# A change to a kernel

A Trainium2 kernel in raw Bass. Each change is traced through the code before it is run; then its result is given, and at the end why.

## The inputs

From the reference program:

~~~python
D_MODEL = 1024
BATCH = 1
SEQ = 1024
DEPTH = 1
CHUNK = 64
Q_BLOCK = 128
SB_HEADS = 8
SB_HEAD_DIM = D_MODEL // SB_HEADS
SB_WIDTH = SB_HEADS * SB_HEAD_DIM
RET_HEADS = 4
RET_KEY_DIM = D_MODEL // RET_HEADS
RET_VAL_DIM = D_MODEL // RET_HEADS
RET_QK_WIDTH = RET_HEADS * RET_KEY_DIM
RET_WIDTH = RET_HEADS * RET_VAL_DIM
ROPE_BASE = 10000.0
EPS = 1e-6
SPLIT_SIZES = (SB_WIDTH, SB_WIDTH, SB_WIDTH, SB_WIDTH,
               RET_QK_WIDTH, RET_QK_WIDTH, RET_WIDTH, RET_WIDTH,
               D_MODEL, D_MODEL)
IN_COLS = sum(SPLIT_SIZES)
SPLIT_POINTS = tuple(int(v) for v in np.cumsum(SPLIT_SIZES)[:-1])
N_META = 16
D_MIX = D_MODEL
GLA_HEADS = 4
GLA_DK = D_MIX // 4 // GLA_HEADS
GLA_DV = D_MIX // 2 // GLA_HEADS
GLA_RANK = 16
GLA_TAU = 16.0
GLA_CHUNK = 64
GLA_PAD = GLA_CHUNK - N_META
SWA_HEADS = 8
SWA_KV_HEADS = 2
SWA_GROUP = SWA_HEADS // SWA_KV_HEADS
SWA_HD = D_MIX // 2 // SWA_HEADS
SWA_WINDOW = 128
SWA_BLOCK = 128
ROPE_DIM = SWA_HD // 4
def setup_inputs(seed=0):
    out = dict(first_inputs(seed))
    for name, value in second_inputs(seed + 1).items():
        if name != "x":
            out[name + "_2"] = value
    return out
def setup_inputs(seed=0):
    import zlib
    import numpy as np
    out = dict(_drawn_inputs(seed))
    spreads = {}
    factors = {'b_merge': 8.0,
     'sb_q_gain': 8.0,
     'sb_k_gain': 8.0,
     'ret_out_gain': 2.82,
     'norm_mix_w_2': 3.441,
     'b_gate_2': 3.183,
     'gla_norm_w_2': 6.839,
     'sinks_2': 64.0,
     'norm_ff_w_2': 10.416,
     'final_norm_w_2': 8.049}
    for name, (base, spread) in spreads.items():
        noise = np.random.default_rng([zlib.crc32(name.encode()), seed]).standard_normal(out[name].shape)
        drawn = base * np.exp(spread * noise) if base else spread * noise
        out[name] = __import__('jax').numpy.asarray(drawn.astype(out[name].dtype))
    for name, factor in factors.items():
        out[name] = (out[name] * factor).astype(out[name].dtype)
    return out
~~~

## The kernel

This version passes the check below. Parts that the changes do not touch are left out, as marked.

~~~python
import numpy as np
import concourse.bass as bass
from concourse import mybir
from contextlib import ExitStack
SEQ, DM = 1024, 1024
P = 128
KT = DM // P
TT = SEQ // P
HALF = 512
BC = 256
META = 16
NT = SEQ + META
# ... lines 13 to 18 left out
def shape_tables():
# ... lines 20 to 23 left out
    tabs = {"rcos": np.cos(ang).astype(f), "rsin": np.sin(ang).astype(f)}
# ... lines 25 to 55 left out
def build(nc, x, norm_gain, w_in, b_merge, sb_q_gain, sb_k_gain, ret_out_gain, w_branch_sb, w_branch_ret, w_out,
# ... lines 57 to 62 left out
    def at(name, shape, dt=f32, off=None):
        size = int(np.prod(shape[1:])) * 4
        o = cur[0] if off is None else off
        t = nc.alloc_sbuf_tensor_at(name, shape, dt, offset=o)
        if off is None:
            cur[0] += size
        return t
# ... lines 70 to 85 left out
    work_at = cur[0]
# ... lines 87 to 93 left out
    KB = 1024
    region = work_at - 64 * KB
    PWR = [at(f"pw_raw{s}", [P, KT, BC], off=region + (64 + 28 * s) * KB) for s in range(2)]
    PWL = [at(f"pw_lo{s}", [P, KT, BC], f32r, off=region + (64 + 28 * s) * KB) for s in range(2)]
    PSR = [at(f"ps_raw{s}", [P, 3, 4, P], off=region + (72 + 28 * s) * KB) for s in range(2)]
    PSL = [at(f"ps_lo{s}", [P, 3, 4, P], f32r, off=region + (72 + 28 * s) * KB) for s in range(2)]
    PWH = [at(f"pw_hi{s}", [P, 7, 4, P], f32r, off=region + (78 + 28 * s) * KB) for s in range(2)]
    T_HI_AT, T_LO_AT = {1: 8, 2: 0, 3: 32, 4: 48}, {1: 24, 2: 16, 3: 40, 4: 56}
    T_hi = {m: at(f"t{m}_hi", [P, 4, HALF], f32r, off=region + T_HI_AT[m] * KB) for m in (1, 2, 3, 4)}
    T_lo = {m: at(f"t{m}_lo", [P, 4, HALF], f32r, off=region + T_LO_AT[m] * KB) for m in (1, 2, 3, 4)}
    T_raw = {m: at(f"t{m}_raw", [P, 4, HALF], off=region + T_LO_AT[m] * KB) for m in (1, 2, 3, 4)}
    B_first = at("first_tokens", [P, KT, HALF], off=region + 48 * KB)
    XJ = at("x_squared", [P, DM], off=region + 32 * KB)
    PQ = [at(f"proj_sq{q}", [P, HALF], off=nb_at + (1 + q) * HALF * 4) for q in range(3)]
    PC = [at(f"proj_out{q}", [P, HALF], off=region + (120 + 2 * q) * KB) for q in range(6)]
    X0 = [at(f"x_in{t}", [P, DM], off=region + (92 + 4 * t if t < 4 else 4 * t - 16) * KB) for t in range(TT)]
    rows = at("rows", [32, P], off=region + 112 * KB)
    GN = at("gain_first", [P, DM], off=region + 108 * KB)
    X0S = [at(f"x_scaled{u}", [P, DM], off=region + (116 + 4 * u) * KB) for u in range(4)]
    pos[0] = work_at
    XT = [work(f"xt{u}", [P, DM]) for u in range(4)]
    XS = [work(f"xs{u}", [P, DM]) for u in range(4)]
    G1 = work("g1", [P, DM])
    pos[0] = work_at
    Q = work("q", [P, 2, SEQ])
    K = work("k", [P, 2, SEQ])
    V = work("v", [P, TT, BC])
    L = [work(f"l{u}", [P, SEQ]) for u in range(2)]
    R = [work(f"r{u}", [P, SEQ]) for u in range(2)]
    C = [work(f"c{u}", [P, SEQ]) for u in range(2)]
    WT = [work(f"wt{u}", [P, TT, 2 * P]) for u in range(2)]
    stage = [work(f"stage{u}", [P, HALF]) for u in range(2)]
    causal = work("causal", [P, P])
    pos[0] = work_at
    S_hi = work("s_hi", [P, KT, SEQ], f32r)
    S_lo = work("s_lo", [P, KT, SEQ], f32r)
    PA = at("gated_first", [P, KT, NT], off=a_at + KT * NT * 4)
    RQ = [at("rq0", [P, 2, SEQ], off=a_at), at("rq1", [P, 2, SEQ], off=work_at)]
    RK = [at("rk0", [P, 2, SEQ], off=a_at + 8 * KB), at("rk1", [P, 2, SEQ], off=work_at + 8 * KB)]
    rcos = at("rcos", [P, SEQ], off=a_at + 16 * KB)
    rsin = at("rsin", [P, SEQ], off=a_at + 20 * KB)
    RT = [at(f"rt{u}", [P, HALF], off=a_at + (24 + 2 * u) * KB) for u in range(4)]
    RV = [at("rv0", [P, TT, BC], off=out_at + 24 * KB), at("rv1", [P, TT, BC], off=work_at + 24 * KB)]
    decay = [at(f"decay{h}", [P, SEQ], off=o) for h, o in enumerate((out_at + 16 * KB, work_at + 64 * KB, work_at + 40 * KB))]
    decay.append(decay[1])
    RG = [at("rg", [P, 2, SEQ], off=work_at + 32 * KB), at("rg_last", [P, 2, SEQ], off=a_at)]
    AT = [at(f"at{u}", [P, SEQ], off=work_at + (56 + 4 * u) * KB) for u in range(2)]
    pos[0] = work_at + 64 * 1024
    XB = [work(f"xb{u}", [P, 2, BC]) for u in range(2)]
    pos[0] = work_at
    SQ = work("sq", [P, 4, SEQ])
    SK = work("sk", [P, 2, NT])
    SV = work("sv", [P, TT, 2, 192])
    SVM = work("svm", [META, 2, 192])
    pcos = work("pcos", [P, NT])
    psin = work("psin", [P, NT])
    rot = work("rot", [P, P])
    dup = work("dup", [P, 2, P])
    window = work("window", [P, KEYS])
    sinks = work("sinks", [P, 8])
    sbuf_at = pos[0]
    SS = [work(f"ss{u}", [P, 4, KEYS]) for u in range(3)]
    SKR = at("skr", [P, NT], off=sbuf_at)
    PR = [work(f"pr{u}", [P, HALF]) for u in range(2)]
    SM = work("sm", [P, 3, 4, 4])
    KMT = work("kmt", [META, P])
    KMR = work("kmr", [P, META])
    PT = [[at(f"pt{u}{c}", [P, HALF], off=out_at + (3 * u + c) * HALF * 4) for c in range(3)] for u in range(2)]
    pos[0] = work_at
# ... lines 163 to 183 left out
    pos[0] = work_at
# ... lines 185 to 190 left out
    with ctx:
# ... lines 192 to 200 left out
        const_in, const_ok = sem("constants_in"), sem("constants_ok")
# ... lines 202 to 238 left out
        MIX_GROUPS = (slice(4, 8), slice(0, 2), slice(2, 4))
        class LateNorm:
# ... lines 241 to 244 left out
            def parts(self, t):
                if t < 0:
                    return (XT[0][0:META, :], XT[1][0:META, :], stats[0:META, 24:25],
                            bank[4][:, 0:KT * META].rearrange("p (k c) -> p k c", c=META), slice(0, META))
                return (X1[:, t, :], XS[t % 4][:, :], stats[:, 16 + t:17 + t],
                        wide(4 + 2 * (t % 2)).rearrange("p (k c) -> p k c", c=P), slice(META + t * P, META + (t + 1) * P))
            def act_stat(self, act, t):
                src, scr, st, _, _ = self.parts(t)
# ... lines 253 to 256 left out
                act.activation(scr, src, ACT.Square, accum_out=st)
                act.drain()
                act.activation(st, st, ACT.Ln, scale=1.0 / DM, bias=self.eps)
                act.drain()
# ... lines 261 to 278 left out
            def dve_scale(self, dve, t):
                src, scr, st, _, _ = self.parts(t)
                dve.wait_ge(self.rstd, self.m + t + 1)
                dve.scalar_tensor_tensor(scr, src, st, G1[0:src.shape[0], :], ALU.mult, ALU.mult).then_inc(self.scaled, 1)
            def dve_lo(self, dve, t):
                _, _, _, turned, c = self.parts(t)
                dve.wait_ge(self.hi, self.m + t + 1)
                dve.tensor_tensor(A_lo[:, :, c], turned, A_hi[:, :, c].bitcast(f32), ALU.subtract).then_inc(self.lo, 1)
            def dve(self, dve, add, next_weights):
# ... lines 288 to 291 left out
                for j in range(5):
                    if j == 1:
                        next_weights()
                    if j < 4:
                        add(j)
# ... lines 297 to 325 left out
        def load_block(sp, n, s, src):
            sp.wait_ge(gp_done, 4 * n + 4)
            w = src.shape[-1]
            sp.dma_start(W_raw[s][:, :, 0:w], src).then_inc(w_loaded[s], 16)
# ... lines 330 to 332 left out
        def split_lo(dve, n, s):
            dve.wait_ge(w_hi, n + 1)
            dve.tensor_tensor(W_lo[s][:, :, :], W_raw[s][:, :, :], W_hi[s][:, :, :].bitcast(f32), ALU.subtract).then_inc(w_lo, 1)
# ... lines 336 to 358 left out
        class HeadNorm:
            def __init__(self, name):
                self.sq, self.ss, self.rs = sem(name + "_squared"), sem(name + "_summed"), sem(name + "_rstd")
            def act_square(self, act, src, j):
                act.activation(NB[j][:, :], src, ACT.Square).then_inc(self.sq, 1)
            def act_rstd(self, act, v, j, ss, width, eps):
                act.wait_ge(self.ss, v)
                act.activation(NB[j][:, :], ss, ACT.Ln, scale=1.0 / width, bias=eps)
                act.drain()
# ... lines 368 to 390 left out
        rot_ok = sem("rotated")
        rqk_in, rvd_in = [sem(f"rqk{s}_in") for s in range(2)], [sem(f"rv_and_decay{s}_in") for s in range(2)]
# ... lines 393 to 419 left out
        spec = [("q_gain", sb_q_gain[0].rearrange("(r c) -> r c", c=P)), ("k_gain", sb_k_gain[0].rearrange("(r c) -> r c", c=P)),
# ... lines 421 to 424 left out
        for name, a in spec:
# ... lines 426 to 444 left out
        def proj_column(n):
            return BC * (n if n < 12 else n + 4 if n < 28 else n + 8)
        def x_kept(n):
            return by_act, n + 1
        def y_kept(n):
            return by_dve, 7 * n + 1
        def z_kept(n):
            return by_dve, 7 * n + 3
        def v_kept(n):
            return by_dve, 7 * n + 5
        def c_kept(n, j):
            return by_dve, 7 * n + (2, 4, 6, 7)[j]
        def product_read(n, o):
            return (x_kept(n), y_kept(n), c_kept(n, 0), z_kept(n), v_kept(n), c_kept(n, 2), c_kept(n, 3))[o]
        PART = ((0, 0), (1, 1), (1, 0), (0, 1))
        def out_tile(n, j):
            return j if j < 2 else 2 * j - 2 + n % 2
        def turns_before(n):
            return 4 * sum(proj_kind(m) == "turn" for m in range(n))
        def stores_before(n, j):
            return 16 * sum(proj_kind(m) != "turn" and out_tile(m, j) == out_tile(n, j) for m in range(n))
        def tile_free(eng, n, j):
            before = [m for m in range(n) if out_tile(m, j) == out_tile(n, j)]
            if before and proj_kind(before[-1]) == "turn":
                eng.wait_ge(post_done, 32 + turns_before(before[-1]) + j + 1)
            elif before:
                eng.wait_ge(c_stored[out_tile(n, j)], stores_before(n, j))
        @block.sync
        def _(sp):
            sp.dma_start(ident[:, :], tab["ident"]).then_inc(const_in, 16)
            for name, a in spec:
                sp.dma_start(rows[COLS[name]:COLS[name] + a.shape[0], :], a).then_inc(const_in, 16)
            def x_tiles(ts):
                for t in ts:
                    sp.dma_start(X0[t][:, :], x_d[t * P:(t + 1) * P, :]).then_inc(x_in[t % 4], 16)
            def proj_weights(n):
                sp.dma_start(PWR[n % 2][:, :, :], w_in[0].rearrange("(k p) c -> p k c", p=P)[:, :, proj_column(n):proj_column(n) + BC]).then_inc(pw_loaded[n % 2], 16)
            x_tiles(range(2))
            sp.dma_start(GN[:, :], norm_gain[0, :].partition_broadcast(P)).then_inc(own_gain, 16)
            x_tiles(range(2, 4))
            proj_weights(0)
            sp.wait_ge(n1_rstd, 4)
            x_tiles(range(4, 8))
            sp.wait_ge(n1_turned, TT)
            proj_weights(1)
            for n in range(2, NPROJ):
                sp.wait_ge(product_done, 7 * n - 7)
                proj_weights(n)
            def attention_inputs(i):
                sp.dma_start(Q[:, :, :], proj_d[ds(i, 1)].rearrange("a p (c t) -> (a p) c t", c=2)).then_inc(qk_in, 16)
                sp.dma_start(K[:, :, :], proj_d[ds(i + 4, 1)].rearrange("a p (c t) -> (a p) c t", c=2)).then_inc(qk_in, 16)
            def attention_values(i):
                sp.dma_start(V[:, :, :], proj_d[ds(i + 8, 1)].rearrange("a p (t c) -> (a p) t c", c=BC)).then_inc(v_in, 16)
            for q in range(6):
# ... lines 499 to 520 left out
            def head_inputs(h):
                s = h % 2
                sp.dma_start(RQ[s][:, :, :], proj_d[12 + h].rearrange("p (c t) -> p c t", c=2)).then_inc(rqk_in[s], 16)
                sp.dma_start(RK[s][:, :, :], proj_d[16 + h].rearrange("p (c t) -> p c t", c=2)).then_inc(rqk_in[s], 16)
# ... lines 525 to 536 left out
            sp.dma_start(rcos[:, :], tab["rcos"]).then_inc(const_in, 16)
            sp.dma_start(rsin[:, :], tab["rsin"]).then_inc(const_in, 16)
# ... lines 539 to 593 left out
        def _(pool):
# ... lines 595 to 613 left out
                                   PC[out_tile(n, j)][:, :]).then_inc(c_stored[out_tile(n, j)], 16)
            with pool.Fori(0, 4) as i:
                for j in range(4):
                    th, ct = j // 2, j % 2
                    pool.wait_ge(g_raw, 8 * i + (5 + j))
                    pool.dma_start(ms_d[:, ds(2 * i + ct, 1), th * HALF:(th + 1) * HALF].rearrange("p a b -> p (a b)"),
                                   stage[j % 2][:, :]).then_inc(pa_stored[j % 2], 16)
                for u in range(2):
                    pool.wait_ge(pa_stored[u], 32 * i + 32)
                pool.sem_inc(stage_free, 1)
            def gate_again(src, k, j):
                th, ct = j // 2, j % 2
                pool.dma_start(NB[j][:, :], src[:, k + ct, th * HALF:(th + 1) * HALF]).then_inc(mg_in[j], 16)
            pool.wait_ge(gated, 4 * 4 + 4)
            for j in range(4):
                gate_again(ms_d, 0, j)
            for b in range(2):
                for j in range(4):
                    th, ct = j // 2, j % 2
                    pool.wait_ge(kept[j], kept_by(COVER + b))
                    pool.dma_start(mr_d[:, 2 * b + ct, th * HALF:(th + 1) * HALF], stage[j % 2][:, :]).then_inc(pa_stored[j % 2], 16)
            for b in range(3):
                for j in range(4):
                    pool.wait_ge(kept[j], kept_by(B1 + b))
                    gate_again(ms_d, 2 * b + 2, j)
            for u in range(2):
                pool.wait_ge(pa_stored[u], 16 * 12)
            pool.wait_ge(ret_scaled, 16)
            for b in range(4):
                for j in range(4):
                    if b:
                        pool.wait_ge(kept[j], kept_by(B2 + b - 1))
                    if b < 2:
                        gate_again(proj_d[28 + b].rearrange("p (c t) -> p c t", c=2), 0, j)
                    else:
                        gate_again(mr_d, 2 * b - 4, j)
            pool.wait_ge(gp_done, done(L5 - 1, 3))
            pool.dma_start(G1[:, :], norm_mix_w_2[0, :].partition_broadcast(P)).then_inc(late_gain, 16)
            pool.dma_start(XT[0][0:META, :], meta_tokens_2).then_inc(meta_in, 16)
            for dst, src in ((pcos[:, :], tab["pcos"]), (psin[:, :], tab["psin"]), (rot[:, :], tab["rot"]),
                             (dup[:, :, :], tab["dup"].rearrange("g p c -> p g c")), (window[:, :], tab["window"]),
                             (sinks[:, :], sinks_2[0, :].partition_broadcast(P))):
                pool.dma_start(dst, src).then_inc(tables_in, 16)
            with pool.Fori(0, 2) as i:
                for s in range(2):
                    n = L5 + 2 * i + s
                    for j in range(4):
                        pool.wait_ge(kept[(j + 2) % 4], n + 1 + j // 2)
                        pool.dma_start(XB[j % 2][:, :, :], x_d[2 * j * P:(2 * j + 2) * P, ds(i * (2 * BC) + s * BC, BC)]
                                       .rearrange("(a p) c -> p a c", p=P)).then_inc(xb_in[j % 2], 16)
            for j in range(4):
                pool.wait_ge(kept[j], kept_by(L5 + 3))
            pool.dma_start(x1_d.rearrange("(t p) d -> p t d", p=P), X1[:, :, :]).then_inc(x1_saved, 16)
            pool.wait_ge(n2.lo, TT + 1)
# ... lines 668 to 670 left out
            for dst, src in ((wgu[:, :], w_gate_up_2[0]), (lvl[:, :, :], tab["levels"]), (restart[:, :], tab["restart"])):
                pool.dma_start(dst, src).then_inc(tables_in, 16)
# ... lines 673 to 685 left out
        def _(act):
            act.preload_act_table_set(LOG_EXP)
            def x_stat(t):
                act.wait_ge(x_in[t % 4], 16 * (t // 4) + 16)
                act.activation(XJ[:, :], X0[t][:, :], ACT.Square, accum_out=stats[:, t:t + 1])
                act.drain()
                act.activation(stats[:, t:t + 1], stats[:, t:t + 1], ACT.Ln, scale=1.0 / DM, bias=1e-6)
                act.drain()
                act.activation(stats[:, t:t + 1], stats[:, t:t + 1], ACT.Exp, scale=-0.5).then_inc(n1_rstd, 1)
            def x_keep(t):
# ... lines 696 to 698 left out
                c = slice((t % 4) * P, (t % 4 + 1) * P)
# ... lines 700 to 744 left out
            def proj_second(n, j):
                kind, e = proj_kind(n), 4 * n + j
                if kind == "norm":
                    act.wait_ge(post_done, e + 1)
                    act.activation(PQ[e % 3][:, :], bank[4 + j], ACT.Ln, scale=1.0 / 128, bias=1e-6)
                    act.drain()
# ... lines 751 to 796 left out
            def half_hi(n, s, h):
                k = slice(4 * h, 4 * h + 4)
# ... lines 799 to 804 left out
            def sb_pair(i, n):
                def softplus_terms(S, between=None):
# ... lines 807 to 812 left out
                    act.drain()
# ... lines 814 to 846 left out
                act.drain()
# ... lines 848 to 897 left out
            for h in range(4):
                head_raw(h, 0)
                head_raw(h, 1)
                if h:
                    head_rstd(h - 1)
                if h == 0:
                    split_hi(act, B2, 0)
                if h == 1:
                    split_hi(act, B2 + 1, 1)
                if h == 3:
                    act.drain()
                    head_squares(h, (0, 1))
                    second_hi(0)
                    second_hi(1)
                head_raw(h, 2)
                act.drain()
                head_squares(h, (2, 3) if h == 3 else range(4))
            second_hi(2)
            second_hi(3)
            head_rstd(3)
            for k in range(4, 8):
                second_hi(k)
            def merged_hi(i):
                for j in range(4):
                    act.wait_ge(kept[j], kept_by(B2 + i))
                for k in range(2 * i, 2 * i + 2):
                    act.activation(A_hi[:, k, META:NT], PA[:, k, META:NT], ACT.Copy).then_inc(m_hi, 1)
            for i in range(3):
                split_hi(act, B2 + 2 + i, i % 2)
                merged_hi(i)
            for j in range(4):
                th, ct = j // 2, j % 2
                t = slice(META + th * HALF, META + (th + 1) * HALF)
                act.wait_ge(kept[j], kept_by(B2 + 3))
                act.activation(A_hi[:, 6 + ct, t], PA[:, 6 + ct, t], ACT.Copy).then_inc(m_hi, 1)
            for b in range(1, 4):
                split_hi(act, L5 + b, b % 2)
            n2.act(act, lambda: split_hi(act, L6, 0))
            act.wait_ge(sv_zero, 2)
            for b in range(2):
                n = L6 + b
                split_hi(act, n + 1, (b + 1) % 2)
                for j in range(4):
                    act.wait_ge(gp_done, done(n, j))
                    act.activation(NB[j][:, :], bank[j], ACT.Copy, scale=0.125).then_inc(q_raw, 1)
            n = L6 + 2
            split_hi(act, n + 1, 1)
            act.wait_ge(extra, 1)
            act.activation(SVM[:, :, 64:128], bank[7][0:META, P:BC].rearrange("p (g d) -> p g d", g=2), ACT.Copy).then_inc(sv_ok, 1)
            act.activation(KMT[:, :], bank[7][0:META, 0:P], ACT.Copy).then_inc(km_ok, 1)
            for j in range(4):
                act.wait_ge(gp_done, done(n, j))
                act.activation(NB[j][:, :], bank[j], ACT.Copy).then_inc(kept[j] if j % 2 else q_raw, 1)
                if j == 1:
                    act.wait_ge(km_turned, 1)
                    act.activation(KMR[:, :], bank[7][:, 0:META], ACT.Copy).then_inc(km_raw, 1)
            for h in range(2):
# ... lines 955 to 995 left out
            for m, (c, lo, hi) in enumerate(pieces):
# ... lines 997 to 1000 left out
                act.drain()
                act.activation(GB[:, c, lo:hi], GB[:, c, lo:hi], ACT.Ln, bias=1.0).then_inc(gx_l, 1)
            def level_exp(p, v):
                act.wait_ge(ge_sub, 9 * p + v + 1)
                act.activation(GE[:, :], GE[:, :], ACT.Abs)
                act.drain()
# ... lines 1007 to 1023 left out
            def silu_mix_gates(g):
                act.drain()
# ... lines 1026 to 1077 left out
            def ff_turn(i, last):
                n = L8 + 8 * i
                for b in range(4):
                    split_hi(act, n + b + 1, (b + 1) % 2)
                    for j in range(4):
# ... lines 1083 to 1085 left out
                        act.drain()
# ... lines 1087 to 1093 left out
            for t in range(TT):
# ... lines 1095 to 1099 left out
                act.drain()
                act.activation(stats[:, t:t + 1], stats[:, t:t + 1], ACT.Ln, scale=1.0 / DM, bias=1e-5)
                act.drain()
                act.activation(stats[:, t:t + 1], stats[:, t:t + 1], ACT.Exp, scale=-0.5).then_inc(fin_rstd, 1)
        @block.vector
        def _(dve):
# ... lines 1106 to 1111 left out
            dve.drain()
            g = COLS["q_gain"]
            dve.tensor_scalar(cols[:, g:g + 1], cols[:, g:g + 1], P ** -0.5, None, ALU.mult).then_inc(const_ok, 1)
            dve.wait_ge(own_gain, 16)
            def x_scale(t):
# ... lines 1117 to 1119 left out
                dve.scalar_tensor_tensor(X0S[t % 4][:, :], X0[t][:, :], stats[:, t:t + 1], GN[:, :], ALU.mult, ALU.mult).then_inc(n1_scaled, 1)
            def x_lo(t):
                c = slice(META + t * P, META + (t + 1) * P)
                dve.wait_ge(n1_hi, t + 1)
                dve.tensor_tensor(A_lo[:, :, c], x_bank(t), A_hi[:, :, c].bitcast(f32), ALU.subtract).then_inc(n1_lo, 1)
            def proj_sums(n):
# ... lines 1126 to 1130 left out
                dve.tensor_tensor(s3, a11, a21, ALU.subtract)
                dve.drain()
                dve.tensor_tensor(a21, a21, a22, ALU.add)
                dve.drain()
                dve.tensor_tensor(s2, a21, a11, ALU.subtract)
                dve.drain()
                dve.tensor_tensor(s4, a12, s2, ALU.subtract).then_inc(pw_sum, 1)
            def proj_lo(n, first):
# ... lines 1139 to 1142 left out
                for q in (A11, A12, A22) if first else (S2, S3, S1, S4):
                    last = dve.tensor_tensor(lo_part(s, q), raw_part(s, q), PWH[s][:, q, :, :].bitcast(f32), ALU.subtract)
# ... lines 1145 to 1158 left out
            def token_lo(m, v):
                dve.wait_ge(t_hi, v)
                dve.tensor_tensor(T_lo[m][:, :, :], T_raw[m][:, :, :], T_hi[m][:, :, :].bitcast(f32), ALU.subtract).then_inc(t_dve, 1)
            b11, b21 = B_first[:, 0:4, :], B_first[:, 4:8, :]
            dve.wait_ge(n1_hi, TT)
            token_sum(3, T_raw[2][:, :, :], T_raw[1][:, :, :], ALU.subtract)
            dve.wait_ge(t_dve, 1)
            token_sum(2, T_raw[3][:, :, :], b11, ALU.add)
            dve.wait_ge(t_dve, 2)
            token_sum(4, b21, T_raw[2][:, :, :], ALU.subtract)
            dve.wait_ge(t_dve, 3)
            token_lo(2, 2)
            token_sum(1, T_raw[1][:, :, :], b11, ALU.subtract)
# ... lines 1172 to 1174 left out
            def head_scale(n, j):
# ... lines 1176 to 1180 left out
                dve.scalar_tensor_tensor(t, t, cols[:, g:g + 1], PQ[e % 3][:, :], ALU.mult, ALU.mult).then_inc(head_scaled, 1)
            def with_product(n, j, o, src):
                dve.wait_ge(product_done, 7 * n + o + 1)
                return dve.tensor_tensor(PC[out_tile(n, j)][:, :], product_bank(n, o), src, ALU.add)
# ... lines 1185 to 1215 left out
            split_lo(dve, L1, 0)
            def half_lo(n, s, h):
                k = slice(4 * h, 4 * h + 4)
                dve.wait_ge(w_hi, n + 1)
                last = dve.tensor_tensor(W_lo[s][:, k, :], W_raw[s][:, k, :], W_hi[s][:, k, :].bitcast(f32), ALU.subtract)
                if h:
                    last.then_inc(w_lo, 1)
            def sb_pair(i, n):
# ... lines 1224 to 1239 left out
                def suffix_sum(S):
# ... lines 1241 to 1244 left out
                    dve.tensor_tensor_scan(C[S % 2][:, 0:w][:, ::-1], L[S % 2][:, 0:w][:, ::-1], R[S % 2][:, 0:w][:, ::-1], 0.0, ALU.add, ALU.add)
# ... lines 1246 to 1248 left out
                for S in range(16):
# ... lines 1250 to 1252 left out
                    dve.drain()
                    dve.tensor_tensor(C[S % 2][:, 0:w], wide(4 + 2 * (S % 2), w), C[S % 2][:, 0:w], ALU.subtract).then_inc(z_used, 1)
# ... lines 1255 to 1261 left out
                        half_lo(n + 1, 1, S - 3)
                    if S in (12, 13):
                        half_lo(n + 2, 0, S - 12)
                keep_attended(6)
                keep_second(15)
                keep_attended(7)
                dve.drain()
                for j in range(4):
                    dve.sem_inc(kept[j], 2)
                for j in range(4):
                    th, ct = j // 2, j % 2
                    dst = OUT[:, ds(2 * i + ct, 1), th * HALF:(th + 1) * HALF].rearrange("p a b -> p (a b)")
                    dve.wait_ge(e1, 4 * i + j + 1)
                    dve.tensor_tensor(dst, dst, NB[j][:, :], ALU.mult).then_inc(gated, 1)
            with dve.Fori(0, 4) as i:
                sb_pair(i, L1 + 2 * i)
            def branch_low(b, ks):
                for k in ks:
                    dve.wait_ge(s_hi, KT * b + k + 1)
                    dve.tensor_tensor(S_lo[:, k, :], OUT[:, k, :], S_hi[:, k, :].bitcast(f32), ALU.subtract).then_inc(s_lo, 1)
            def merged_lo(v, k, t):
                dve.wait_ge(m_hi, v)
                c = slice(META + t.start, META + t.stop)
                dve.tensor_tensor(A_lo[:, k, c], PA[:, k, c], A_hi[:, k, c].bitcast(f32), ALU.subtract).then_inc(m_lo, 1)
            split_lo(dve, COVER + 1, 1)
            branch_low(0, range(KT))
            split_lo(dve, B1, 0)
            split_lo(dve, B1 + 1, 1)
            def rotate(h, m):
                s, src, th = h % 2, (RQ, RK)[m // 2], m % 2
                dve.wait_ge(rqk_in[s], 32 * (h // 2) + 32)
                c, sn = rcos[:, th * HALF:(th + 1) * HALF], rsin[:, th * HALF:(th + 1) * HALF]
                t1, t2 = src[s][:, 0, th * HALF:(th + 1) * HALF], src[s][:, 1, th * HALF:(th + 1) * HALF]
                dve.tensor_tensor(RT[0][:, :], t1, c, ALU.mult)
                dve.tensor_tensor(RT[1][:, :], t2, sn, ALU.mult)
                dve.tensor_tensor(RT[2][:, :], t1, sn, ALU.mult)
                dve.tensor_tensor(RT[3][:, :], t2, c, ALU.mult)
                dve.drain()
                dve.tensor_tensor(t1, RT[0][:, :], RT[1][:, :], ALU.subtract)
                dve.tensor_tensor(t2, RT[2][:, :], RT[3][:, :], ALU.add).then_inc(rot_ok, 1)
                dve.drain()
            dve.wait_ge(const_in, 16 * (3 + len(spec)))
            for i in range(4):
                n = B1 + i
                for j in range(4):
                    th, ct = j // 2, j % 2
                    dve.wait_ge(gp_done, done(n, j))
                    dve.wait_ge(mg_sig, 4 * i + j + 1)
                    dve.tensor_tensor(PA[:, 2 * i + ct, META + th * HALF:META + (th + 1) * HALF], bank[j], NB[j][:, :], ALU.mult).then_inc(kept[j], 1)
                if i < 2:
                    split_lo(dve, n + 2, i)
                rotate(0, i)
            def head_norm(h):
                for j in range(4):
                    th, ct = j // 2, j % 2
                    o = OUT[:, 2 * h + ct, th * HALF:(th + 1) * HALF]
                    c = COLS["ret_gain"] + 2 * h + ct
                    dve.wait_ge(rn.rs, 2 * h + th + 1)
                    dve.scalar_tensor_tensor(o, o, cols[:, c:c + 1], NB[2 * th][:, :], ALU.mult, ALU.mult).then_inc(ret_scaled, 1)
                dve.wait_ge(rg_in[h // 3], 16 * (h % 3) + 16)
                for j in range(4):
                    th, ct = j // 2, j % 2
                    o = OUT[:, 2 * h + ct, th * HALF:(th + 1) * HALF]
                    dve.wait_ge(ret_scaled, 4 * h + j + 1)
                    dve.tensor_tensor(o, o, RG[h // 3][:, ct, th * HALF:(th + 1) * HALF], ALU.mult).then_inc(ret_kept, 1)
            for h in range(4):
                dve.wait_ge(rvd_in[h % 2], 32 * (h // 2) + 32)
                for kb in range(TT):
                    w = SEQ - P * kb
                    dve.wait_ge(a_done, 8 * h + kb + 1)
                    if kb >= 2 or h:
                        dve.wait_ge(rv_part, 8 * h + kb - 1)
                    dve.tensor_tensor(AT[kb % 2][:, 0:w], wide(4 + 2 * (kb % 2), w), decay[h][:, 0:w], ALU.mult).then_inc(at_ready, 1)
                    if kb < 4 and h < 3:
                        rotate(h + 1, kb)
                    if kb == 5 and h:
                        head_norm(h - 1)
                if h < 2:
                    split_lo(dve, B2 + h, h)
                if h == 3:
                    dve.wait_ge(ret_kept, 12)
                    branch_low(1, range(2))
                dve.wait_ge(rv_part, 8 * h + 8)
                dve.tensor_copy(OUT[:, 2 * h + 1, HALF:SEQ], bank[3]).then_inc(raw_dve, 1)
            branch_low(1, range(2, 6))
            head_norm(3)
            branch_low(1, range(6, 8))
            for i in range(4):
                n = B2 + i
                if i < 3:
                    split_lo(dve, n + 2, i % 2)
                if i:
                    for k in range(2 * i - 2, 2 * i):
                        merged_lo(k + 1, k, slice(0, SEQ))
                for j in range(4):
                    th, ct = j // 2, j % 2
                    dve.wait_ge(gp_done, done(n, j))
                    dve.wait_ge(mg_in[j], 16 * (5 + i))
                    dst = PA[:, 2 * i + ct, META + th * HALF:META + (th + 1) * HALF]
                    dve.tensor_tensor(NB[j][:, :], bank[j], NB[j][:, :], ALU.mult)
                    dve.drain()
                    dve.tensor_tensor(dst, dst, NB[j][:, :], ALU.add).then_inc(kept[j], 1)
                    if i == 3 and j % 2:
                        for c in range(2):
                            merged_lo(7 + 2 * th + c, 6 + c, slice(th * HALF, (th + 1) * HALF))
            def residual_blocks(B, again, norm):
                def add(b, j):
                    dve.wait_ge(gp_done, done(B + b, j))
                    dve.wait_ge(xb_in[j % 2], again + 32 * b + 16 * (j // 2) + 16)
                    dve.tensor_tensor(X1[:, 2 * j:2 * j + 2, b * BC:(b + 1) * BC], bank[j].rearrange("p (a c) -> p a c", a=2),
                                      XB[j % 2][:, :, :], ALU.add).then_inc(kept[j], 1)
                for b in range(3):
                    split_lo(dve, B + b + 1, (b + 1) % 2)
                    for j in range(4):
                        add(b, j)
                norm.dve(dve, lambda j: add(3, j), lambda: split_lo(dve, B + 4, 0))
            residual_blocks(L5, 0, n2)
            dve.wait_ge(tables_in, 16 * 6)
            dve.wait_ge(x1_saved, 16)
            m = 0
            for b in range(3):
                n = L6 + b
                split_lo(dve, n + 1, (b + 1) % 2)
                for j in range(4 if b < 2 else 3):
                    th, ct = j // 2, j % 2
                    if b < 2:
                        lo, hi, dst, kj = META + th * HALF, META + (th + 1) * HALF, SQ[:, 2 * b + ct, th * HALF:(th + 1) * HALF], kept[j]
                    else:
                        lo, hi = ((META, META + HALF), (META + HALF, NT), (0, META))[j]
                        dst, kj = SKR[:, lo:hi], (kept[0], kept[2], extra_kept)[j]
                    w = hi - lo
                    dve.wait_ge(q_rot, m + 1)
                    dve.tensor_tensor(PR[m % 2][:, 0:w], bank[4 + m % 2][:, 0:w], psin[:, lo:hi], ALU.mult)
                    raw = NB[j] if b < 2 else (NB[0], NB[2], KMR)[j]
                    dve.tensor_tensor(dst, raw[:, 0:w], pcos[:, lo:hi], ALU.mult)
                    dve.drain()
                    dve.tensor_tensor(dst, dst, PR[m % 2][:, 0:w], ALU.add).then_inc(kj, 1)
                    m += 1
            def window_front(E):
# ... lines 1401 to 1405 left out
                dve.tensor_tensor(SS[u][:, :, lo:], ps[:, 0:4, lo:KEYS], window[:, lo:].unsqueeze(1).broadcast_to([P, 4, KEYS - lo]), ALU.add).then_inc(s_copied, 1)
                dve.wait_ge(s_copied, E + 1)
                dve.tensor_reduce(SM[:, u, 0, :], SS[u][:, :, lo:], AX.X, ALU.max)
                dve.drain()
                dve.tensor_tensor(SM[:, u, 0, :], SM[:, u, 0, :], sinks[:, 4 * g:4 * g + 4], ALU.max)
                dve.drain()
                dve.tensor_tensor(SM[:, u, 2, :], sinks[:, 4 * g:4 * g + 4], SM[:, u, 0, :], ALU.subtract)
                dve.tensor_scalar(SM[:, u, 0, :], SM[:, u, 0, :], -1.0, None, ALU.mult)
                dve.drain().then_inc(s_max, 1)
            def window_back(E):
# ... lines 1416 to 1418 left out
                dve.tensor_tensor(SM[:, u, 3, :], SM[:, u, 1, :], SM[:, u, 2, :], ALU.add)
                dve.drain()
                dve.reciprocal(SM[:, u, 3, :], SM[:, u, 3, :])
                dve.drain()
                dve.tensor_tensor(SS[u][:, :, lo:], SS[u][:, :, lo:], SM[:, u, 3, :].unsqueeze(2).broadcast_to([P, 4, KEYS - lo]), ALU.mult).then_inc(p_ready, 1)
# ... lines 1424 to 1443 left out
            for b in range(3):
                split_lo(dve, L6 + 4 + b, b % 2)
            dve.tensor_scalar(GD[:, 0:2], cols[:, COLS["gate_b"]:COLS["gate_b"] + 2], -1.0, -CLAMP, ALU.mult, ALU.add)
            dve.wait_ge(tables_in, 16 * 9)
            pieces = [(c, lo, hi) for c in range(2) for lo, hi in ((META, META + HALF), (META + HALF, NT), (0, META))]
            def gate_clamp(m):
                c, lo, hi = pieces[m]
                dve.wait_ge(gx_done, m + 1)
                dve.tensor_scalar(GB[:, c, lo:hi], bank[4 + m % 2][:, 0:hi - lo], cols[:, COLS["gate_b"] + c:COLS["gate_b"] + c + 1], -CLAMP,
                                  ALU.add, ALU.max).then_inc(gx_clamped, 1)
# ... lines 1454 to 1457 left out
            for m, (c, lo, hi) in enumerate(pieces):
# ... lines 1459 to 1461 left out
                dve.tensor_tensor(GB[:, c, lo:hi], GB[:, c, lo:hi], GT[m % 2][:, 0:hi - lo], ALU.add).then_inc(gx_r, 1)
            dve.wait_ge(gx_r, 6)
            for c in range(2):
                dve.tensor_tensor_scan(GE[:, :], restart[:, :], GB[:, c, META:NT], 0.0, ALU.mult, ALU.add)
                dve.tensor_tensor_scan(KEM[:, :], restart[:, 1:1 + META], GB[:, c, 0:META], 0.0, ALU.mult, ALU.add)
                dve.drain()
                dve.tensor_copy(GB[:, c, META:NT], GE[:, :])
                dve.tensor_copy(GB[:, c, 0:META], KEM[:, :])
                dve.drain()
            NL = len(GLA_LEVELS)
            def from_ref(p, w):
                b = GB[:, p, META:NT].rearrange("p (n w) -> p n w", w=2 * w)
                dve.tensor_tensor(GE[:, :].rearrange("p (n w) -> p n w", w=2 * w), b, b[:, :, w - 1:w].broadcast_to([P, SEQ // (2 * w), 2 * w]),
                                  ALU.subtract).then_inc(ge_sub, 1)
            def level_operands(p, v):
# ... lines 1477 to 1481 left out
                dve.tensor_tensor(QE[v % 2][:, :], GQ[:, p, :], GE[:, :], ALU.mult)
                dve.tensor_tensor(KE[v % 2][:, :], GK[:, p, META:NT], GE[:, :], ALU.mult).then_inc(qk_ok, 1)
# ... lines 1484 to 1486 left out
                else:
                    dve.drain().then_inc(ge_sub, 1)
            mixed = []
            def mix_lo(th, g):
                mixed.append((th, g))
                k, c = MIX_GROUPS[g], slice(META + th * HALF, META + (th + 1) * HALF)
                dve.wait_ge(m_hi, 10 + len(mixed))
                dve.tensor_tensor(A_lo[:, k, c], OUT[:, k, th * HALF:(th + 1) * HALF], A_hi[:, k, c].bitcast(f32),
                                  ALU.subtract).then_inc(m_lo, 1)
            from_ref(0, GLA_LEVELS[0])
            split_lo(dve, L6 + 7, 1)
            level_operands(0, 0)
            split_lo(dve, L6 + 8, 0)
            dve.wait_ge(sv_zero, 3)
            for p in range(2):
                for v in range(1, NL - 1):
# ... lines 1503 to 1505 left out
                    if v == 5:
                        split_lo(dve, L6 + 9 + p, (p + 1) % 2)
                dve.wait_ge(ge_exp, 9 * p + NL)
                dve.tensor_tensor(QE[1][:, :], GQ[:, p, :], GE[:, :], ALU.mult)
                dve.tensor_tensor(KEM[:, :], GB[:, p, 0:META], GB[:, p, META - 1:META].broadcast_to([P, META]), ALU.subtract)
                dve.drain()
                b = GB[:, p, META:NT].rearrange("p (n w) -> p n w", w=P)
                dve.tensor_tensor(GE[:, :].rearrange("p (n w) -> p n w", w=P), b, b[:, :, P - 1:P].broadcast_to([P, TT, P]),
                                  ALU.subtract).then_inc(ge_sub, 1)
                level_keep(dve, p, NL - 2)
                dve.wait_ge(ge_exp, 9 * p + NL + 1)
                dve.tensor_tensor(KEM[:, :], GK[:, p, 0:META], KEM[:, :], ALU.mult)
                dve.tensor_tensor(KE[1][:, :], GK[:, p, META:NT], GE[:, :], ALU.mult)
                dve.drain().then_inc(qe_ok2, 1)
# ... lines 1520 to 1522 left out
                for t in range(TT):
# ... lines 1524 to 1528 left out
                    else:
                        dve.scalar_tensor_tensor(GS[t % 2][:, :], GS[(t - 1) % 2][:, :], GD[:, 1 + t:2 + t], bank[2 + t % 2][:, 0:256],
                                                 ALU.mult, ALU.add).then_inc(st_ok, 1)
# ... lines 1532 to 1539 left out
                for j in range(4):
                    dve.wait_ge(gn.rs, 4 * p + j + 1)
                    dve.scalar_tensor_tensor(NB[j][:, :], bank[4 + j], cols[:, COLS["gla_gain"]:COLS["gla_gain"] + 1], NB[j][:, :],
                                             ALU.mult, ALU.mult)
                dve.drain()
                for th in range(2):
                    dve.wait_ge(mg_ok, 1 if p == 0 else 2 + th)
                    for h in range(2):
                        dst = OUT[:, 2 * p + h, th * HALF:(th + 1) * HALF]
                        dve.tensor_tensor(as_gate(p, dst), as_gate(p, NB[2 * h + th][:, :]), mix_gate(p, 2 * th + h), ALU.mult).then_inc(go_kept, 1)
# ... lines 1550 to 1557 left out
            def ff_turn(i, last):
                n = L8 + 8 * i
                for b in range(4):
                    split_lo(dve, n + b + 1, (b + 1) % 2)
                    for j in range(4):
                        th, ct = j // 2, j % 2
                        dve.wait_ge(f_hi, 16 * i + 4 * b + j + 1)
                        dve.tensor_tensor(FS[j % 2][:, :], NB[j][:, :], NB[j][:, :], ALU.mult)
                        dve.drain()
                        dve.tensor_tensor(F_lo[:, 2 * b + ct, th * HALF:(th + 1) * HALF], FS[j % 2][:, :],
                                          F_hi[:, 2 * b + ct, th * HALF:(th + 1) * HALF].bitcast(f32), ALU.subtract).then_inc(kept[j], 1)
                for b in range(4):
                    if not last or b < 3:
                        split_lo(dve, n + 4 + b + 1, (b + 1) % 2)
                    for j in range(4):
                        dve.wait_ge(gp_done, done(n + 4 + b, j))
                        h = X1[:, 2 * j:2 * j + 2, b * BC:(b + 1) * BC]
                        dve.tensor_tensor(h, bank[j].rearrange("p (a c) -> p a c", a=2), h, ALU.add).then_inc(kept[j], 1)
# ... lines 1576 to 1578 left out
            def final_scale(t):
# ... lines 1580 to 1582 left out
                dve.scalar_tensor_tensor(YB[t % 4][:, :], X1[:, t, :], stats[:, t:t + 1], GF[:, :], ALU.mult, ALU.mult).then_inc(fin_ok, 1)
# ... lines 1584 to 1589 left out
        def _(pe):
            pe.wait_ge(const_in, 16 * (1 + len(spec)))
# ... lines 1592 to 1604 left out
            th0, th1 = slice(META, META + HALF), slice(META + HALF, NT)
            all4 = slice(0, HALF)
# ... lines 1607 to 1659 left out
            def sb_pair(i, n):
# ... lines 1661 to 1671 left out
                def turn(S):
# ... lines 1673 to 1677 left out
                    for kb in range(step(S)[1] + 1):
                        last = pe.transpose(wide(0)[:, kb * P:(kb + 1) * P], C[S % 2][:, kb * P:(kb + 1) * P], ident[:, :])
                    last.then_inc(tr_done, 1)
                def weigh(q):
# ... lines 1682 to 1688 left out
                    for kb in range(qt + 1):
                        lo = P if kb == qt else 0
                        last = pe.matmul(bank[2][:, lo:2 * P], V[:, kb, c * P:(c + 1) * P], WT[c][:, kb, lo:2 * P],
                                         start=(kb == 0), stop=(kb == qt))
# ... lines 1693 to 1733 left out
            def scores(h, kb):
                s, w = h % 2, SEQ - P * kb
                if kb >= 2 or h:
                    pe.wait_ge(at_ready, 8 * h + kb - 1)
                if kb == 0:
                    pe.wait_ge(rot_ok, 4 * h + 4)
                    if h >= 2:
                        pe.wait_ge(rn.rs, 2 * h - 2)
                for lo in range(0, w, HALF):
                    e = min(w, lo + HALF)
                    for c in range(2):
                        last = pe.matmul(wide(4 + 2 * (kb % 2))[:, lo:e], RK[s][:, c, kb * P:(kb + 1) * P],
                                         RQ[s][:, c, kb * P + lo:kb * P + e], start=(c == 0), stop=(c == 1))
                last.then_inc(a_done, 1)
            def weigh(h, kb):
                s = h % 2
                pe.wait_ge(at_ready, 8 * h + kb + 1)
                for th in range(2):
                    lo, hi = max(th * HALF, kb * P), (th + 1) * HALF
                    if lo >= hi:
                        continue
                    for c in range(2):
                        last = pe.matmul(bank[2 * th + c][:, lo - th * HALF:HALF], RV[s][:, kb, c * P:(c + 1) * P],
                                         AT[kb % 2][:, lo - kb * P:hi - kb * P], start=(kb == 0), stop=(kb == 4 * th + 3))
# ... lines 1758 to 1764 left out
            for h in range(4):
# ... lines 1766 to 1774 left out
                for kb in range(TT):
                    weigh(h, kb)
                    if h and kb == 4:
                        head_sums(h - 1)
                    if kb < TT - 2:
                        scores(h, kb + 2)
# ... lines 1781 to 1815 left out
            def meta_rows(out_ap, s, lo):
                c = slice(lo, lo + P)
                return small(out_ap, lambda k: ((W_hi[s][:, k, c], A_hi[:, k, 0:META]), (W_hi[s][:, k, c], A_lo[:, k, 0:META]),
                                                (W_lo[s][:, k, c], A_hi[:, k, 0:META])))
            def meta_tokens(out_ap, s, lo, hi):
                c = slice(lo, hi)
                return small(out_ap, lambda k: ((A_hi[:, k, 0:P], W_hi[s][:, k, c]), (A_hi[:, k, 0:P], W_lo[s][:, k, c]),
                                                (A_lo[:, k, 0:P], W_hi[s][:, k, c])))
            def rope_product(m, src, w=HALF):
# ... lines 1825 to 1829 left out
                pe.matmul(bank[4 + m % 2][:, 0:w], rot[:, :], src, start=True, stop=True).then_inc(q_rot, 1)
# ... lines 1831 to 1876 left out
            def window_scores(E):
# ... lines 1878 to 1880 left out
                for h in range(4):
                    head = 4 * g + h
                    half = slice(64 * (head % 2), 64 * (head % 2) + 64)
# ... lines 1884 to 1902 left out
            def window_out(E):
# ... lines 1904 to 1909 left out
                for odd in range(2):
                    c, v = slice(odd * 2 * P, (odd + 1) * 2 * P), slice(64 * (1 - odd), 64 * (1 - odd) + P)
# ... lines 1912 to 1936 left out
            for j in range(2):
                pe.wait_ge(kept[j], n + 1)
                t = slice(META + j * HALF, META + (j + 1) * HALF)
# ... lines 1940 to 1966 left out
            def level(p, v):
                if v < NL - 1:
                    pe.wait_ge(qk_ok, 7 * p + v + 1)
                for h in range(2):
# ... lines 1971 to 1973 left out
                    half = slice(64 * h, 64 * h + 64)
# ... lines 1975 to 2005 left out
            for p in range(2):
# ... lines 2007 to 2025 left out
                for t in range(TT):
# ... lines 2027 to 2031 left out
                    for h in range(2):
                        half = slice(64 * h, 64 * h + 64)
# ... lines 2034 to 2092 left out
~~~

## The check

Each version is built for the chip and then run in the instruction-level simulator with its race detector on. The run must end, and the outputs must be finite and agree with the reference within bounds. A version can fail by a data race, a semaphore race, a deadlock, NaN or inf, wrong values, a read of memory that it has not written, or a refusal by the build. The simulator fills memory that was never written with NaN and refuses most reads of bytes that still belong to an earlier tile.

## Change 1, to the kernel above

~~~diff
--- before.py
+++ after.py
@@ -132,6 +132,7 @@
     RK = [at("rk0", [P, 2, SEQ], off=a_at + 8 * KB), at("rk1", [P, 2, SEQ], off=work_at + 8 * KB)]
     rcos = at("rcos", [P, SEQ], off=a_at + 16 * KB)
     rsin = at("rsin", [P, SEQ], off=a_at + 20 * KB)
+    RTP = [at(f"rtp{u}", [P, HALF], off=work_at + (16 + 2 * u) * KB) for u in range(4)]
     RT = [at(f"rt{u}", [P, HALF], off=a_at + (24 + 2 * u) * KB) for u in range(4)]
     RV = [at("rv0", [P, TT, BC], off=out_at + 24 * KB), at("rv1", [P, TT, BC], off=work_at + 24 * KB)]
     decay = [at(f"decay{h}", [P, SEQ], off=o) for h, o in enumerate((out_at + 16 * KB, work_at + 64 * KB, work_at + 40 * KB))]
@@ -469,6 +470,19 @@
                 eng.wait_ge(post_done, 32 + turns_before(before[-1]) + j + 1)
             elif before:
                 eng.wait_ge(c_stored[out_tile(n, j)], stores_before(n, j))
+        def rotate(eng, h, m):
+            s, src, th, tmp = h % 2, (RQ, RK)[m // 2], m % 2, RTP if h and m else RT
+            eng.wait_ge(rqk_in[s], 32 * (h // 2) + 32)
+            c, sn = rcos[:, th * HALF:(th + 1) * HALF], rsin[:, th * HALF:(th + 1) * HALF]
+            t1, t2 = src[s][:, 0, th * HALF:(th + 1) * HALF], src[s][:, 1, th * HALF:(th + 1) * HALF]
+            eng.tensor_tensor(tmp[0][:, :], t1, c, ALU.mult)
+            eng.tensor_tensor(tmp[1][:, :], t2, sn, ALU.mult)
+            eng.tensor_tensor(tmp[2][:, :], t1, sn, ALU.mult)
+            eng.tensor_tensor(tmp[3][:, :], t2, c, ALU.mult)
+            eng.drain()
+            eng.tensor_tensor(t1, tmp[0][:, :], tmp[1][:, :], ALU.subtract)
+            eng.tensor_tensor(t2, tmp[2][:, :], tmp[3][:, :], ALU.add).then_inc(rot_ok, 1)
+            eng.drain()
         @block.sync
         def _(sp):
             sp.dma_start(ident[:, :], tab["ident"]).then_inc(const_in, 16)
@@ -638,6 +652,10 @@
                     gate_again(ms_d, 2 * b + 2, j)
             for u in range(2):
                 pool.wait_ge(pa_stored[u], 16 * 12)
+            pool.wait_ge(const_in, 16 * (3 + len(spec)))
+            for h in range(1, 4):
+                for m in range(1, 4):
+                    rotate(pool, h, m)
             pool.wait_ge(ret_scaled, 16)
             for b in range(4):
                 for j in range(4):
@@ -1287,19 +1305,6 @@
             branch_low(0, range(KT))
             split_lo(dve, B1, 0)
             split_lo(dve, B1 + 1, 1)
-            def rotate(h, m):
-                s, src, th = h % 2, (RQ, RK)[m // 2], m % 2
-                dve.wait_ge(rqk_in[s], 32 * (h // 2) + 32)
-                c, sn = rcos[:, th * HALF:(th + 1) * HALF], rsin[:, th * HALF:(th + 1) * HALF]
-                t1, t2 = src[s][:, 0, th * HALF:(th + 1) * HALF], src[s][:, 1, th * HALF:(th + 1) * HALF]
-                dve.tensor_tensor(RT[0][:, :], t1, c, ALU.mult)
-                dve.tensor_tensor(RT[1][:, :], t2, sn, ALU.mult)
-                dve.tensor_tensor(RT[2][:, :], t1, sn, ALU.mult)
-                dve.tensor_tensor(RT[3][:, :], t2, c, ALU.mult)
-                dve.drain()
-                dve.tensor_tensor(t1, RT[0][:, :], RT[1][:, :], ALU.subtract)
-                dve.tensor_tensor(t2, RT[2][:, :], RT[3][:, :], ALU.add).then_inc(rot_ok, 1)
-                dve.drain()
             dve.wait_ge(const_in, 16 * (3 + len(spec)))
             for i in range(4):
                 n = B1 + i
@@ -1310,7 +1315,7 @@
                     dve.tensor_tensor(PA[:, 2 * i + ct, META + th * HALF:META + (th + 1) * HALF], bank[j], NB[j][:, :], ALU.mult).then_inc(kept[j], 1)
                 if i < 2:
                     split_lo(dve, n + 2, i)
-                rotate(0, i)
+                rotate(dve, 0, i)
             def head_norm(h):
                 for j in range(4):
                     th, ct = j // 2, j % 2
@@ -1332,8 +1337,8 @@
                     if kb >= 2 or h:
                         dve.wait_ge(rv_part, 8 * h + kb - 1)
                     dve.tensor_tensor(AT[kb % 2][:, 0:w], wide(4 + 2 * (kb % 2), w), decay[h][:, 0:w], ALU.mult).then_inc(at_ready, 1)
-                    if kb < 4 and h < 3:
-                        rotate(h + 1, kb)
+                    if kb == 0 and h < 3:
+                        rotate(dve, h + 1, 0)
                     if kb == 5 and h:
                         head_norm(h - 1)
                 if h < 2:
~~~

### Trace

1. The diff, in order.
 - Adds `RTP`, four [P, HALF] f32 tiles at `work_at + 16` to `+24` KB.
 - Adds a shared `rotate(eng, h, m)`: reads `rcos`, `rsin`, rewrites `RQ`/`RK`, increments `rot_ok`, and picks `RTP` if `h and m`, else `RT`.
 - Pool, after `pa_stored[u] >= 192`: waits `const_in`, then nine rotations (h 1..3, m 1..3), before `ret_scaled`.
 - Vector's own `rotate` goes. Its four head 0 calls stay.
 - Vector's later calls shrink from kb 0..3 to kb == 0 only.

2. Space for `RTP`. Each tile is 512*4 = 2 KB, so the span is 16 to 24 KB. Neighbours: `rq1` 0-8, `rk1` 8-16, `rv1` 24-32, `rg` 32-40, `decay[2]` 40-44, `AT` 56-64 and `decay[1]` 64-68 KB. No overlap among the retention tiles. `S_hi` planes k=4,5 also lie there. The first projection reads all eight planes for each block, and `rq1`/`rk1` lie on planes 0..3, so a load that respects those reads implies planes 4,5 are finished too. The exact SP wait is among the left-out lines.

3. Later owner: `second_hi(4)` and `second_hi(5)` rewrite 16-24 KB. They come after head 3's outputs, those after `scores(3, 0)`, which waits `rot_ok >= 16`. Total increments are 4 + 3 on Vector and 9 on Pool, 16 in all, so this wait needs every one. Closed.

4. Legality on Pool. The operands are f32 SBUF tiles on 128 partitions; none is PSUM. The Trainium skill (GPSIMD Engine Reference) says consecutive Pool instructions do not order the eight cores, but a core serves its own 16 partitions, and here each product is consumed on its own partition. A `drain` also separates producers from consumers. Pool's m=1 writes `RQ` th=1, m=2 `RK` th=0, m=3 `RK` th=1; Vector's m=0 writes `RQ` th=0. The halves are disjoint, and `RT` against `RTP` keeps the scratch apart. `rcos`/`rsin` are read only, after the `const_in` wait.

5. Does Pool deadlock? Its new waits are `rqk_in[1] >= 32`, `rqk_in[0] >= 64` and `rqk_in[1] >= 64`. Its next old wait, `ret_scaled >= 16`, concerns `head_norm(0..3)`; value 16 comes from all four heads, so Pool was idle over the whole stage before. The printed Pool work due in that stage is none. No cycle is visible.

6. Now `rot_ok`. PE: `if kb == 0: pe.wait_ge(rot_ok, 4 * h + 4)`. Head 0 needs 4, meaning rotations (0,0) to (0,3). Before the change Vector alone incremented, in program order, so value 4 named exactly those four. Now two engines add to it. Question: can Pool's (1,1), (1,2), (1,3) arrive before Vector's (0,3)?

7. Pool's position. Before the new block it ran `pool.wait_ge(kept[j], kept_by(B1 + b))` for b = 0..2. Vector's order is: block B1 kept, rotate(0,0); B1+1 kept, rotate(0,1); B1+2 kept, rotate(0,2); B1+3 kept, rotate(0,3). The wait on B1+2 therefore guarantees only (0,0) and (0,1), value 2. The `pa_stored` waits concern DMA stores of block COVER+1 and earlier and add nothing about the head 0 rotations.

8. The other gate is `rqk_in[1] >= 32`, from `head_inputs(1)`. Its destinations, at `work_at`, need the B1+3 products finished reading `S_hi`. That is PE progress, `gp_done` for B1+3. It does not say that Vector has evacuated that block's banks or run (0,3). After the last `gp_done` of B1+3 Vector still has a multiply into `PA` and then all of rotate(0,3), perhaps (0,2) too. The SP wait lines are not printed, so an extra wait there on `a_done` cannot be excluded, but nothing in the old code needed one: the old rotations of head 1 were ordered by Vector's own stream, behind `a_done >= 1`.

9. By numbers: Vector has posted (0,0), (0,1), (0,2), value 3. Pool sees `rqk_in[1]` = 32 and posts (1,1): value 4. PE's head 0 wait passes with (0,3) missing. (0,3) is m=3, the upper half of `RK[0]`, used from kb=4 on. With Vector at 2, two Pool posts reach 4 and (0,2), the lower half of `RK[0]` that kb=0 reads at once, is missing too. So the same wait can be met by different increments from unordered engines, and the data hazard on `RK[0]` follows from it. DMA latency may keep the real timing benign, but no semaphore states that order.

10. Later heads. Head 1's wait for 8: contributions are 4 + Vector (1,0) + Pool's three. Could head 2 posts substitute? Pool's (2,m) need `rqk_in[0] >= 64`, and that reload of `RQ[0]` has to follow head 0's scores. `scores(0, 7)` waits `at_ready >= 6`, issued after Vector's (1,0). Pool's own (1,m) precede (2,m) in its stream. Vector's (2,0) sits behind `a_done >= 9`, after the wait for 8. So value 8 is sound. Head 3 against head 2 follows the same pattern, with `RQ[1]`'s reload behind head 1's scores. The gap is at head 0, where the old code's guard, the Vector order behind `a_done >= 1`, left together with kb 1..3.

11. Weighing. Space, engine legality, scratch separation and the total of 16 close. The unclosed point is `rot_ok >= 4`: Pool's head 1 increments are ordered by the printed lines only after Vector's second rotation, and are unordered with PE's wait. A detector that checks ordering should report it on `rot_ok` itself, on any timing; the `RK[0]` data race is its consequence and ranks second. The remaining doubt is the unprinted SP wait before `head_inputs(1)`. The forecast is a semaphore race.

Verdict before the run: it fails with a semaphore race (chance of passing: 12 in 100).

### Result

The version failed with a semaphore race.

~~~text
SemaphoreRace: Pool (I-1004) increments semaphore 170:rotated from 5 to 6 and is not ordered after PE (I-11101)'s wait for it >= 4, which can be met by DVE (I-5200) (incremented it to 3), DVE (I-5221) (incremented it to 4) and also by DVE (I-5200) (incremented it to 3) and this update: on hardware the wait may pass after either.
~~~

## Trying a fix

Step 9 found it: Pool's `rotated` update, here 5 to 6, can replace DVE's fourth head 0 increment in PE's wait for 4. Pool's first rotation needs an edge after that wait. `a_done >= 1`, posted by `scores(0, 0)`, supplies it; step 10's later waits need none.

~~~diff
--- before.py
+++ after.py
@@ -654,4 +654,5 @@
                 pool.wait_ge(pa_stored[u], 16 * 12)
             pool.wait_ge(const_in, 16 * (3 + len(spec)))
+            pool.wait_ge(a_done, 1)
             for h in range(1, 4):
                 for m in range(1, 4):
~~~

PE posts `a_done` 1 only after its wait for 4, so all nine Pool increments follow that wait, and Vector's head 1 increment already does. No cycle appears: `scores(0, 0)` needs only Vector's four rotations, and the total stays 16. The remaining risk is in left-out SP waits: the reload of `RQ[0]` likely follows all head 0 scores, which would order Pool's head 2 increments after those counted to 8. A hidden data race is less likely. Chance of passing: 86 in 100.

The patched version passed the check.

The pass confirms the added edge and bears out step 10: Pool's head 2 and head 3 posts raised no race, though the try's "need none" rested on left-out SP waits. It was not run on a chip. The patch cures the fault and keeps all nine Pool rotations; it gives up their possible overlap with the work before `scores(0, 0)` completes, on PE and on Vector. The try's "needs an edge after that wait" is too narrow: an edge after Vector's four counted increments, such as `pool.wait_ge(rot_ok, 4)`, would also order Pool's posts. A separate semaphore for Pool's posts, waited on by PE as well, would be another mend. Neither was run.

## Why change 1 failed

The rule behind the message: an increment that a wait for at least a count did not count, and that can replace one it counted, must be ordered after that wait, or after the increments that the wait counted. Pool's post was ordered after neither. Before the change one in-order engine posted every increment, and head 1's rotations sat behind `dve.wait_ge(a_done, 8 * h + kb + 1)`, which follows PE's wait.

A chip would be exposed: the Trainium skill (Architecture) says engines run in parallel and synchronize only through semaphores. If two Pool posts came before Vector's (0,2), PE could read the lower half of `RK[0]` in `scores(0, 0)` unrotated or half rewritten. This follows from the printed waits; no run showed wrong values.

The trace in hindsight. Steps 7 and 8 and the count in step 9 decided it, and they hold. Step 9 goes too far where it lets a data hazard follow from a missing (0,3) as well. The upper half of `RK[0]` is first read in `scores(0, 4)`, which waits for `at_ready >= 3`, and Vector posts that after its (0,3). Only a missing (0,2) exposes `RK[0]`. Step 5's list of Pool's new waits leaves out the `const_in` wait, which steps 1 and 4 name.

Steps 2, 8 and 10 leaned on the unprinted SP waits around `head_inputs`, and step 3 on the unprinted `second_hi`. The first result settles step 8's doubt: no hidden wait orders Pool's post after PE's wait. The patched version's pass bears out steps 3 and 10, whose orders the patch does not add. It does not test step 2's argument alone, because the new `a_done` wait also puts Pool's writes to `RTP` after the first projection's reads of `S_hi`.

The second fault named, the `RK[0]` data race, was not reported. In the patched version head 0's wait for 4 can be met only by Vector's four rotations, so that race has no way in.

To carry over. When part of a counted series moves to a second engine that posts to the same semaphore, check for each threshold whether the new engine's first post is ordered after the earlier wait or after the increments it counted, and which guard (here Vector's `a_done` wait) the moved work loses.
